# A change to a kernel

A Trainium2 kernel in Tile. Each change is traced through the code before it is run; then its result is given, and at the end why.

## The inputs

From the reference program:

~~~python
D_MODEL = 1024
BATCH = 1
SEQ = 1024
DEPTH = 1
DEC_BATCH = 8
DEC_SEQ = 1
PAST_LEN = 8192
PAGE_SIZE = 128
BRANCH_W = D_MODEL // 2
N_BRANCH = 3
CONV_W = 3
CONV_GROUPS = 8
CHUNK = 128
SGU_HEADS = 8
SGU_HEAD_DIM = BRANCH_W // SGU_HEADS
POOL_WINDOWS = (2, 4, 8, 16)
POOL_GROUPS = len(POOL_WINDOWS)
POOL_GROUP_DIM = BRANCH_W // POOL_GROUPS
POOL_BUF = max(POOL_WINDOWS) - 1
EPS = 1e-6
IN_SIZES = (BRANCH_W, BRANCH_W, BRANCH_W, BRANCH_W,
            BRANCH_W, BRANCH_W, BRANCH_W,
            BRANCH_W, BRANCH_W,
            D_MODEL, D_MODEL, D_MODEL)
IN_COLS = sum(IN_SIZES)
IN_SPLITS = [int(s) for s in np.cumsum(IN_SIZES)[:-1]]
kernel_name = 'hybrid_conv_sgu_pool_decoder_step'
_first_inputs = setup_inputs
_narrow_inputs = setup_inputs
~~~

The reference program's inputs, by name, type and shape:

~~~text
x_prompt: float32 [1, 1024, 1024]
x_sample: float32 [8, 1, 1024]
c_prompt: float32 [1, 1024]
c_sample: float32 [8, 1024]
state_conv: float32 [1, 8, 2, 512]
state_pool: float32 [1, 8, 15, 512]
w_ada: float32 [1, 1024, 3072]
b_ada: float32 [1, 3072]
norm_g: float32 [1, 1024]
w_in: float32 [1, 1024, 7680]
conv_w: float32 [1, 3, 512]
conv_b: float32 [1, 512]
lnv_g: float32 [1, 512]
lnv_b: float32 [1, 512]
sgu_w: float32 [1, 8, 128, 128]
sgu_b: float32 [1, 8, 128]
pool_w: float32 [1, 4, 128, 128]
pool_b: float32 [1, 512]
pool_scale: float32 [1, 512]
w_branch: float32 [1, 3, 512, 1024]
w_out: float32 [1, 1024, 1024]
final_g: float32 [1024]
~~~

## The kernel

This version passes the check below. Parts that the changes do not touch are left out, as marked.

~~~python
from contextlib import ExitStack
import numpy as np
import concourse.bass as bass
import concourse.tile as tile
from concourse import mybir
from concourse._compat import with_exitstack
from concourse.masks import make_identity
F32 = mybir.dt.float32
F32R = mybir.dt.float32r
AF = mybir.ActivationFunctionType
ALU = mybir.AluOpType
AX = mybir.AxisListType
P = 128
D = 1024
W = 512
SEQ = 1024
NS = 8
T = SEQ + NS
CN = 344
NC = T // CN
KD = D // P
KW = W // P
NH = 8
EPS = 1e-6
SLOT = 1040
NSLOT = 47
NG1 = 6
EARLY = 2
HP, HS = SEQ // 2, NS // 2
H = HP + HS
HC = H // 2
GC = ((0, 416, 4), (416, 356, 4), (772, 252, 2), (SEQ, NS, 1))
QC = ((0, 416, 4, None), (416, 360, 4, 96), (776, 256, 2, 252))
OC = ((128, 388, 4), (644, 388, 4), (0, 256, 2))
OE = 128
WIN = (2, 4, 8, 16)
def f32(ap):
    return ap.bitcast(F32)
@with_exitstack
def hybrid_step_kernel(ctx: ExitStack, tc: tile.TileContext, ins, outs):
    nc = tc.nc
    ctx.enter_context(tc.manual_schedule())
    cp = ctx.enter_context(tc.tile_pool(name="const", bufs=1))
    sp = ctx.enter_context(tc.tile_pool(name="slots", bufs=NSLOT))
    sm = ctx.enter_context(tc.tile_pool(name="small", bufs=2))
    pp = ctx.enter_context(tc.tile_pool(name="psum", bufs=8, space=bass.MemoryType.PSUM))
    dp = ctx.enter_context(tc.tile_pool(name="spill", bufs=1, space=bass.MemoryType.DRAM))
    def S(name, cols=SLOT, dt=F32, rows=P):
        return sp.tile([rows, cols], dt, tag="T", name=name)
    def S3(name, a, b, dt=F32):
        return sp.tile([P, a, b], dt, tag="T", name=name)
    def DR(name):
        return dp.tile([P, T], F32, tag=name, name=name)
    def halves(ap):
        return ap.rearrange("p (h t) -> p h t", h=2)
    def samples(ap):
        return halves(ap)[:, :, HP:H]
    def by_half(ap):
        return ap.rearrange("p (h t) -> p h t", h=2)
    def PS(name):
        return pp.tile([P, 512], F32, tag="ps", name=name)
    V, A_, G_, PE, Q = nc.vector, nc.scalar, nc.gpsimd, nc.tensor, nc.sync
    def split(src, hi, lo):
        A_.activation(hi, src, AF.Copy)
        V.tensor_tensor(lo, src, f32(hi), ALU.subtract)
    def newton(r, v, q):
        V.tensor_tensor(q, r, r, ALU.mult)
        V.scalar_tensor_tensor(q, q, -0.5, v, ALU.mult, ALU.mult)
        V.scalar_tensor_tensor(r, q, 1.5, r, ALU.add, ALU.mult)
    def chunk(c):
        return slice(c * CN, (c + 1) * CN)
    pk = cp.tile([P, 8 * 9 + 24 + 16], F32, name="pk")
# ... lines 73 to 77 left out
    ones = cp.tile([P, P], F32, name="ones")
    V.memset(ones, 1.0)
    eps = cp.tile([P, 1], F32, name="eps")
    G_.memset(eps, EPS)
    ident = cp.tile([P, P], F32, name="ident")
    make_identity(nc, ident)
    sel = cp.tile([P, NS], F32, name="sel")
    V.tensor_reduce(sel, ident.rearrange("p (g j) -> p j g", g=4)[:, 0:NS, :], axis=AX.X, op=ALU.add)
    invc = cp.tile([P, 16], F32, name="invc")
    for t in range(16):
        G_.memset(invc[:, t : t + 1], 1.0 / (t + 1))
    sc = cp.tile([P, KD, 32], F32, name="sc")
    V.memset(sc, 0.0)
    warm = cp.tile([P, 1], F32, name="warm")
# ... lines 92 to 94 left out
    b1 = cp.tile([P, KD], F32, name="b1")
    V.tensor_scalar_add(b1, b_ada[:, 8:16], 1.0)
    Ac = cp.tile([P, KD, 9], F32, name="Ac")
    Sc = cp.tile([P, KD, 9], F32, name="Sc")
    gt = cp.tile([P, KD, 9], F32, name="gt")
    hs = cp.tile([P, KD, 32], F32, name="hs")
# ... lines 101 to 104 left out
    xsm = cp.tile([P, KD, NS], F32, name="xsm")
# ... lines 106 to 121 left out
    def load_ada(k):
        t = [S3(f"ada{k}_{h}", 4, 256) for h in range(2)]
        for h in range(2):
            Q.dma_start(t[h], ins["ada"][k, :, 4 * h : 4 * h + 4, :])
        return t
    def load_w1(k):
        t = S(f"w1r{k}", NG1 * P)
        Q.dma_start(t, ins["w1"][k])
        return t
# ... lines 131 to 145 left out
    def add_square(c, k, xk, acc):
        n = QC[c][1]
        if k == 0:
            acc[c] = S(f"sqa{c}", n)
        sq = sm.tile([P, 512], F32, tag="sq", name=f"sq{c}_{k}")[:, :n] if k else acc[c]
        if c == 1:
            A_.activation(sq, xk[k], AF.Square)
        else:
            G_.tensor_tensor(sq, xk[k], xk[k], ALU.mult)
        if k:
            G_.tensor_tensor(acc[c], acc[c], sq, ALU.add)
    def row_sums(ps, sq, n, nb, start, stop):
        bs = n // nb
        for b in range(nb):
            PE.matmul(ps[:bs, b : b + 1], lhsT=sq[:, b * bs : (b + 1) * bs], rhs=ones[:, 0:1], start=start and b == 0,
                      stop=stop, skip_group_check=True)
    def rsqrt_mean(name, ps, n, nb):
        bs = n // nb
        v, r, q = (sm.tile([P, 4], F32, tag=f"rm{i}", name=f"rm{i}{name}")[:bs, :nb] for i in range(3))
        V.tensor_scalar(v, ps[:bs, :nb], 1.0 / D, EPS, ALU.mult, ALU.add)
        A_.activation(r, ps[:bs, :nb], AF.Sqrt, scale=1.0 / D, bias=eps[:bs])
        V.reciprocal(r, r)
        newton(r, v, q)
        dg = S(f"dg{name}", n)
        V.tensor_tensor(dg[:bs].rearrange("p (b t) -> p b t", b=nb),
                        ident[:bs, :bs].rearrange("p (o t) -> p o t", o=1).to_broadcast([bs, nb, bs]),
                        r.rearrange("p (b o) -> p b o", o=1).to_broadcast([bs, nb, bs]), ALU.mult)
        return dg
    def spread(name, dg, n, nb):
        bs = n // nb
        ps = PS(f"sp{name}")
        PE.matmul(ps[:, :n], lhsT=ones[:bs, :], rhs=dg[:bs, :n], start=True, stop=True)
        return ps[:, :n]
    def rstd(c, src):
        n, nb = QC[c][1:3]
        if c:
            ps = PS(f"ss{c}")
            row_sums(ps, src, n, nb, True, True)
            src = ps
        return rsqrt_mean(f"x{c}", src, n, nb)
    def rstd_all(c, dg):
        n, nb = QC[c][1:3]
        ps = spread(f"x{c}", dg, n, nb)
        r = S(f"rB{c}", n)
        A_.activation(r, ps, AF.Copy)
        return r
    def h_norm(c, k):
        m = QC[c][1]
        th = S(f"th{c}_{k}", 2 * m)
        V.tensor_tensor(th[:, :m], xs[c][k], rs_[c], ALU.mult)
        return th
    def h_mod(c, k, th):
        c0, m, _, at_ = QC[c]
        t, h = th[:, :m], th[:, m:]
        if c == 0:
            V.tensor_scalar(h, t, Ac[:, k, 0:1], Sc[:, k, 0:1], ALU.mult, ALU.add)
        else:
            for a, b in ((0, at_), (at_ + HS, m)):
                if a < b:
# ... lines 205 to 211 left out
    def h_lo(c, k, th):
        c0, m = QC[c][:2]
        V.tensor_tensor(hlo[k][:, c0 : c0 + m], th[:, m:], f32(hhi[k][:, c0 : c0 + m]), ALU.subtract)
    def build_h(c, ks):
        th = {}
        n = len(ks)
        for i in range(n + 2):
            if i < n:
                th[i] = h_norm(c, ks[i])
            if 0 <= i - 1 < n:
                h_mod(c, ks[i - 1], th[i - 1])
            if i - 2 >= 0:
                h_lo(c, ks[i - 2], th[i - 2])
    def ada_mm(k, t):
        ps = PS(f"pada{k}")
        for r in range(2):
            for g in range(4):
                kk = 4 * r + g
                PE.matmul(ps[32 * g : 32 * g + 32, :256], lhsT=sc[:, kk, :], rhs=t[r][:, g, :],
                          start=r == 0, stop=r == 1)
        sb = sm.tile([P, 256], F32, tag="adap", name=f"adap{k}")
        A_.activation(sb, ps[:, :256], AF.Copy)
        return sb, ps[:, 256:512]
    def ada_tr(k, sb, ps):
        for h in range(2):
            PE.transpose(ps[:, h * P : (h + 1) * P], sb[:, h * P : (h + 1) * P], ident)
        s = sm.tile([P, 2, 9], F32, tag="adas", name=f"adas{k}")
        V.tensor_reduce(s, ps.rearrange("p (h g j) -> p h j g", h=2, g=4)[:, :, 0:9, :],
                        axis=AX.X, op=ALU.add)
        V.tensor_scalar(Sc[:, k, :], s[:, 0, :], b_ada[:, k : k + 1], None, ALU.add)
        V.tensor_scalar(Ac[:, k, :], s[:, 1, :], b1[:, k : k + 1], norm_g[:, k : k + 1], ALU.add, ALU.mult)
    w1hi, w1lo = [], []
    def split_w1_hi(k):
        w1hi.append(S(f"w1h{k}", NG1 * P, F32R))
        A_.activation(w1hi[k], w1r[k], AF.Copy)
    def split_w1_lo(k):
        w1lo.append(S(f"w1l{k}", NG1 * P, F32R))
        V.tensor_tensor(w1lo[k], w1r.pop(k), f32(w1hi[k]), ALU.subtract)
    def warm_up(n):
        ps = PS("warm") if n else None
        for i in range(n):
            PE.matmul(ps[:, :P], lhsT=ones, rhs=ones, start=True, stop=True)
    warm_up(13)
    x0 = load_x(0)
    Q.dma_start(xsm, ins["xT3"])
    ada = {0: load_ada(0)}
    w1r = {0: load_w1(0)}
# ... lines 259 to 261 left out
    dg0 = rstd(0, ss0)
    sb = {0: ada_mm(0, ada.pop(0))}
    split_w1_hi(0)
    rs_[0] = rstd_all(0, dg0)
    ada_tr(0, *sb[0])
    build_h(0, [0])
    split_w1_lo(0)
    sb[1] = ada_mm(1, ada.pop(1))
    warm_up(5)
    acc1 = [PS(f"g1_{m}") for m in range(NG1)]
    acc_q = {}
    todo = {}
    def at(k, m, f):
        todo.setdefault((k, m), []).append(f)
    slots = [(k, m) for k in range(2, KD) for m in (0, 2, 4)]
    for i in range(KD):
        at(*slots[i + 1], lambda i=i: add_square(1, i, xs[1], acc_q))
        at(5, 3, lambda i=i: add_square(2, i, xs[2], acc_q))
# ... lines 280 to 283 left out
    def mm3(o, k, f, cols, start, stop):
        PE.matmul(o, lhsT=w1hi[k][:, f], rhs=hhi[k][:, cols], start=start, stop=False)
        PE.matmul(o, lhsT=w1hi[k][:, f], rhs=hlo[k][:, cols], start=False, stop=False)
        PE.matmul(o, lhsT=w1lo[k][:, f], rhs=hhi[k][:, cols], start=False, stop=stop)
    for k in range(KD):
        if k + 2 < KD:
# ... lines 290 to 295 left out
        for m in range(NG1):
            f = slice(m * P, (m + 1) * P)
            if m == 0 and k + 1 < KD:
                split_w1_hi(k + 1)
                split_w1_lo(k + 1)
            if m == (k == 0) and k + 1 < KD:
                ada_tr(k + 1, *sb.pop(k + 1))
                build_h(0, [k + 1])
            if m == NG1 // 2:
                if k + 2 < KD:
                    sb[k + 2] = ada_mm(k + 2, ada.pop(k + 2))
            for f_ in todo.get((k, m), ()):
                f_()
            mm3(acc1[m][:, : QC[0][1]], k, f, slice(0, QC[0][1]), k == 0, k == KD - 1)
    jobs = []
    behind = []
    class Job:
        def __init__(self, dma=None, split=None, mm=None, post=None, dur=0.0, ahead=(34.0, 23.0)):
            self.dma, self.split, self.mm, self.post = dma, split, mm, post
            self.dur, self.ahead = dur, ahead
            jobs.append(self)
    def later(cost, f):
        behind.append((cost, f))
    def do_behind(us=None):
        while behind and (us is None or us > 0):
            cost, f = behind.pop(0)
            f()
            if us is not None:
                us -= cost
    def wjob(name, src, parts, kk, rhs, post, share=None, idx=0, ahead=(34.0, 23.0)):
        st = share if share is not None else {}
        def dma():
            if "raw" in st:
                return
            st["raw"] = S(f"{name}r", parts * kk * P)
            Q.dma_start(st["raw"], src)
        def spl():
            if "hi" in st:
                return
            st["hi"] = S(f"{name}h", parts * kk * P, F32R)
            st["lo"] = S(f"{name}l", parts * kk * P, F32R)
            split(st["raw"], st["hi"], st["lo"])
        def mm():
            rhi, rlo = rhs()
            ps = [PS(f"{name}{idx}p{c}") for c in range(NC)]
            for k in range(kk):
                f = slice((idx * kk + k) * P, (idx * kk + k + 1) * P)
                for c in range(NC):
                    PE.matmul(ps[c][:, :CN], lhsT=st["hi"][:, f], rhs=rhi[k][:, chunk(c)], start=k == 0, stop=False)
                for c in range(NC):
                    PE.matmul(ps[c][:, :CN], lhsT=st["hi"][:, f], rhs=rlo[k][:, chunk(c)], start=False, stop=False)
                for c in range(NC):
                    PE.matmul(ps[c][:, :CN], lhsT=st["lo"][:, f], rhs=rhi[k][:, chunk(c)], start=False,
                              stop=k == kk - 1)
            st["ps", idx] = [p[:, :CN] for p in ps]
        Job(dma, spl, mm, lambda: post(st["ps", idx]), dur=kk * NC * 3 * 0.157, ahead=ahead)
    h_ops = lambda: (hhi, hlo)
    n_w = [0]
    def win_job(name, post):
        wjob(name, ins["win"][n_w[0]], 1, KD, h_ops, post)
        n_w[0] += 1
    def evac(dst, ps, func):
        for c in range(NC):
            A_.activation(dst[:, chunk(c)], ps[c], func)
    y_d = {(br, j): DR(f"yd{br}_{j}") for br in range(3) for j in range(KW)}
    sig_d = {(br, m): DR(f"sd{br}_{m}") for br in range(3) for m in range(KD)}
    def finish_y(y, br, j):
        Q.dma_start(y_d[br, j], y)
    tt = {}
    def t_sums(k):
        a, b = S(f"ha{k}", T), S(f"hb{k}", T)
        G_.tensor_tensor(a, f32(hhi[k]), f32(hlo[k]), ALU.add)
        G_.tensor_tensor(b, f32(hhi[k + 4]), f32(hlo[k + 4]), ALU.add)
        if k % 2 == 0:
            tt["f", k // 2] = S3(f"t1f{k}", 2, H)
        t1 = tt["f", k // 2][:, k % 2, :]
        V.tensor_tensor(t1, a[:, H:], a[:, :H], ALU.subtract)
        t3 = b[:, H:]
        V.tensor_tensor(t3, b[:, H:], a[:, H:], ALU.subtract)
        t2 = a[:, :H]
        V.tensor_tensor(t2, t3, a[:, :H], ALU.add)
        t4 = b[:, :H]
        V.tensor_tensor(t4, b[:, :H], t2, ALU.subtract)
        return t3, t2, t4
    def t_split(n, k, t):
        o = tt[n, k] = S3(f"t{n}_{k}", 2, H, F32R)
        split(t, o[:, 0, :], o[:, 1, :])
    def t_jobs(k):
        st = {}
        later(3.0, lambda: st.update(t=t_sums(k)))
        for i, n in enumerate((3, 2, 4)):
            later(0.7, lambda i=i, n=n: t_split(n, k, st["t"][i]))
    def t1_split():
        for k in range(KW):
            split(tt["f", k // 2][:, k % 2, :], hhi[k][:, H:], hlo[k][:, H:])
        del tt["f", 0], tt["f", 1]
    def b_block(n, k, cols):
        if n in ("B11", "T1"):
            c = slice(cols.start + H * (n == "T1"), cols.stop + H * (n == "T1"))
            return hhi[k][:, c], hlo[k][:, c]
        if n in ("B21", "B22"):
            c = slice(cols.start + H * (n == "B22"), cols.stop + H * (n == "B22"))
            return hhi[k + KW][:, c], hlo[k + KW][:, c]
        return tt[n, k][:, 0, cols], tt[n, k][:, 1, cols]
    def pair_jobs(name, n1, n2, post, o1=None, after=None):
        st = {}
        cs = [slice(i * HC, (i + 1) * HC) for i in range(2)]
        def dma():
            for x, n in (("a", n1), ("b", n2)):
                st[x] = S(f"{name}{x}", KD * P)
                Q.dma_start(st[x], ins["win"][n])
        def spl(i, src):
            def f():
                a, b = st["a"], st["b"]
                if i == 1:
                    s = st["s"] = S3(f"{name}s", 2, W)
                    V.tensor_tensor(s[:, 0, :], b[:, :W], b[:, W:], ALU.add)
                    V.tensor_tensor(s[:, 1, :], s[:, 0, :], a[:, :W], ALU.subtract)
                if i == 4:
                    V.tensor_tensor(b[:, :W], a[:, :W], b[:, :W], ALU.subtract)
                if i == 5:
                    V.tensor_tensor(a[:, W:], a[:, W:], st["s"][:, 1, :], ALU.subtract)
                w = st["w", i] = S3(f"{name}w{i}", 2, W, F32R)
                split(src(), w[:, 0, :], w[:, 1, :])
            return f
        def mm(i, bank, blk, start, stop):
            def f():
                w = st["w", i]
                for s in range(2):
                    if start:
                        st[bank, s] = PS(f"{name}{bank}{s}")
                    o = st[bank, s][:, :HC]
                    for k in range(KW):
                        bh, bl = b_block(blk, k, cs[s])
                        f_ = slice(k * P, (k + 1) * P)
                        PE.matmul(o, lhsT=w[:, 0, f_], rhs=bh, start=start and k == 0, stop=False,
                                  skip_group_check=True)
                        PE.matmul(o, lhsT=w[:, 0, f_], rhs=bl, start=False, stop=False, skip_group_check=True)
                        PE.matmul(o, lhsT=w[:, 1, f_], rhs=bh, start=False, stop=stop and k == KW - 1,
                                  skip_group_check=True)
                del st["w", i]
            return f
        def snap(bank, to):
            def f():
                st[to] = S(f"{name}{to}", H)
                for s in range(2):
                    A_.activation(st[to][:, cs[s]], st[bank, s][:, :HC], AF.Copy)
            return f
        def first(half, bank, other):
            def f():
                if "O1" not in st and o1 is None:
                    st["O1"] = S(f"{name}o1", T)
                for s in range(2):
                    ps, x = st[bank, s][:, :HC], st[other][:, cs[s]]
                    if o1 is None:
                        V.tensor_tensor(st["O1"][:, half * H + s * HC : half * H + (s + 1) * HC], ps, x, ALU.add)
                    else:
                        o1(half, s, ps, x)
                    del st[bank, s]
                del st[other]
            return f
        def second():
            st["O2"] = S(f"{name}o2", T)
            for s in range(2):
                V.tensor_tensor(st["O2"][:, H + s * HC : H + (s + 1) * HC], st["B1", s][:, :HC], st["p5"][:, cs[s]],
                                ALU.add)
            del st["p5"]
        def last():
            post(st.pop("O1", None), st.pop("O2"), [st.pop(("B1", s))[:, :HC] for s in range(2)])
            st.clear()
        a = lambda h: (lambda: st["a"][:, h * W : (h + 1) * W])
        b = lambda h: (lambda: st["b"][:, h * W : (h + 1) * W])
        sm_ = lambda h: (lambda: st["s"][:, h, :])
        steps = (
            (a(0), "B1", "B11", True, False, snap("B1", "p1")),
            (sm_(0), "B5", "T1", True, False, snap("B5", "p5")),
            (sm_(1), "B1", 2, False, False, snap("B1", "u2")),
            (a(1), "B2", "B21", True, True, first(0, "B2", "p1")),
            (b(0), "B1", 3, False, False, second),
            (a(1), "B5", "B22", False, True, first(1, "B5", "u2")),
            (b(1), "B1", 4, False, True, last),
        )
        for i, (src, bank, blk, start, stop, do) in enumerate(steps):
            Job(dma if i == 0 else None, spl(i, src), mm(i, bank, blk, start, stop), do, dur=2.85, ahead=(24.0, 6.0))
            if after and i in after:
                after[i]()
    u = [S(f"u{j}", T) for j in range(KW)]
    sgb = [S(f"sgb{j}", T) for j in range(NG1 - KW)]
    def g1_post(c, m, ps):
        c0, n = QC[c][:2]
        if m < KW:
            A_.activation(u[m][:, c0 : c0 + n], ps[:, :n], AF.Gelu_apprx_tanh)
        else:
            A_.activation(sgb[m - KW][:, c0 : c0 + n], ps[:, :n], AF.Silu)
    for m in range(NG1):
        g1_post(0, m, acc1[m])
    def g1_job(c, m0):
        c0, n = QC[c][:2]
        st = {}
        def mm():
            if c == 1:
                if m0 == 2:
                    xs["d2"] = rstd(2, acc_q[2])
                if m0 == 4:
                    rs_[2] = rstd_all(2, xs["d2"])
                    build_h(2, range(KD))
            for m in (m0, m0 + 1):
                st[m] = PS(f"g1_{c}_{m}")
            for k in range(KD):
                for m in (m0, m0 + 1):
                    f = slice(m * P, (m + 1) * P)
                    mm3(st[m][:, :n], k, f, slice(c0, c0 + n), k == 0, k == KD - 1)
        def post():
            for m in (m0, m0 + 1):
                g1_post(c, m, st[m])
            if c == 2 and m0 == 4:
                for j in range(NG1 - KW):
                    later(1.3, lambda j=j: gate_u(j))
        Job(mm=mm, post=post, dur=7.9 if c == 1 else 5.7)
    def gate_u(j):
        V.tensor_tensor(u[j], u[j], sgb[j], ALU.mult)
        sgb[j] = None
    for c in (1, 2):
        for m0 in range(0, NG1, 2):
            g1_job(c, m0)
    bv = {}
    NV = SEQ // P
    vstat = cp.tile([P, NV + 1, 2], F32, name="vstat")
    def bv_dma():
        bv["raw"] = []
        for i in range(4):
            t = S3(f"bvr{i}", 2, W)
            Q.dma_start(t, ins["wbv"][:, 2 * i : 2 * i + 2, :])
            bv["raw"].append(t)
    def bv_split():
        bv["hi"], bv["lo"] = [], []
        for i in range(4):
            bv["hi"].append(S3(f"bvh{i}", 2, W, F32R))
            bv["lo"].append(S3(f"bvl{i}", 2, W, F32R))
            split(bv["raw"][i], bv["hi"][i], bv["lo"][i])
    def bv_dma2():
        bv["g"] = S3("lnv", 2, W)
        Q.dma_start(bv["g"][:, 0, :], ins["lnv_g"].partition_broadcast(P))
        Q.dma_start(bv["g"][:, 1, :], ins["lnv_b"].partition_broadcast(P))
        bv["ws"] = S3("ws", NH, P)
        Q.dma_start(bv["ws"], ins["wsT"])
        G_.affine_select(out=bv["ws"], in_=bv["ws"], pattern=[[0, NH], [1, P]], compare_op=ALU.is_ge,
                         fill=0.0, base=0, channel_multiplier=-1)
        bv["bias"] = S3("sgub", 4, P)
        bv["w00"] = cp.tile([P, 4], F32, name="w00")
        for e in range(2):
            rows = slice(64 * e, 64 * e + 64)
            Q.dma_start(bv["bias"][rows], ins["sgu_b"].rearrange("(g e) t -> e g t", e=2)[e].partition_broadcast(64))
            Q.dma_start(bv["w00"][rows], ins["w00"][e].partition_broadcast(64))
    def bv_job(i):
        st = {}
        c0 = i * P + HS * (i >= NV // 2)
        cols = slice(c0, c0 + P)
        def mm():
            ps = st["ps"] = PS(f"bv{i}")
            for k in range(KD):
                whi, wlo = bv["hi"][k // 2][:, k % 2, :], bv["lo"][k // 2][:, k % 2, :]
                lh, ll = hhi[k][:, cols], hlo[k][:, cols]
                PE.matmul(ps, lhsT=lh, rhs=whi, start=k == 0, stop=False)
                PE.matmul(ps, lhsT=lh, rhs=wlo, start=False, stop=False)
                PE.matmul(ps, lhsT=ll, rhs=whi, start=False, stop=k == KD - 1)
        def post():
            if i % 2 == 0:
                bv["v", i // 2] = S3(f"v{i // 2}", 2, W)
            v_stat(i, bv["v", i // 2][:, i % 2, :], st["ps"], P)
            if i in (3, 7):
                bv["rs", i // 4] = v_rsqrt(i - 3, 4, P)
            if i >= 4:
                v_norm_t(i - 4)
        Job({0: bv_dma2, 2: lambda: small_dma()}.get(i), None, mm, post, dur=5.6, ahead=(6.0, 6.0))
    def v_stat(i, v, ps, n):
        A_.activation(v, ps, AF.Gelu_apprx_tanh)
        b6 = sm.tile([P, 6], F32, tag="bn", name=f"bn{i}")
        V.bn_stats(b6[:n], v)
        V.bn_aggr(vstat[:n, i, :], b6[:n])
    def v_rsqrt(i0, m, n):
        va, rs, q = (sm.tile([P, 4], F32, tag=f"vn{j}", name=f"vn{j}_{i0}")[:n, :m] for j in range(3))
        V.tensor_scalar(va, vstat[:n, i0 : i0 + m, 1], EPS, None, ALU.add)
        A_.activation(rs, va, AF.Sqrt)
        V.reciprocal(rs, rs)
        newton(rs, va, q)
        return rs
    def v_norm(i, v, rs, n):
        V.tensor_scalar(v, v, vstat[:n, i, 0:1], rs, ALU.subtract, ALU.mult)
        V.tensor_tensor(v, v, bv["g"][:n, 0, :], ALU.mult)
        V.tensor_tensor(v, v, bv["g"][:n, 1, :], ALU.add)
    def v_norm_t(i):
        v_norm(i, bv["v", i // 2][:, i % 2, :], bv["rs", i // 4][:, i % 4 : i % 4 + 1], P)
        if i == NV - 1:
            Q.dma_start(outs["v_p"], bv["v", 3][:, 1, :])
    def bvs_mm():
        ps = PS("bvs")
        for r in range(2):
            for g in range(4):
                kk = 4 * r + g
                PE.matmul(ps[32 * g : 32 * g + 32, :], lhsT=hs[:, kk, :], rhs=bv["raw"][kk // 2][:, kk % 2, :],
                          start=r == 0, stop=r == 1)
        bv["vp"] = S("vp", W)
        A_.activation(bv["vp"], ps, AF.Copy)
        bv["raw"] = None
    def bvs_sum():
        bv["ps"] = PS("bvs2")
        PE.matmul(bv["ps"][:NS], lhsT=sel, rhs=bv["vp"], start=True, stop=True)
    def bvs_post():
        bv["vs"] = S("vs", W)[:NS]
        v_stat(NV, bv["vs"], bv["ps"][:NS], NS)
        v_norm(NV, bv["vs"], v_rsqrt(NV, 1, NS), NS)
        Q.dma_start(outs["v_s"], bv["vs"])
    def sgu_job(g):
        st = {}
        def mm():
            for hf in range(2):
                ps = st[hf] = PS(f"mix{g}_{hf}")
                for c in range(4):
                    ch = 4 * hf + c
                    for e in range(2):
                        v = bv["v", ch // 2][:, ch % 2, g * P + 64 * e : g * P + 64 * e + 64]
                        PE.matmul(ps[64 * e : 64 * e + 64, c * P : (c + 1) * P], lhsT=v,
                                  rhs=bv["ws"][:, 2 * g + e, :], start=True, stop=True)
            st["s"] = PS(f"vsT{g}")
            PE.transpose(st["s"][:, :NS], bv["vs"][:, g * P : (g + 1) * P], ident[:NS, :NS])
        def post():
            for hf in range(2):
                m = S(f"mixb{g}_{hf}", 512)
                V.tensor_tensor(m.rearrange("p (c t) -> p c t", c=4), st[hf].rearrange("p (c t) -> p c t", c=4),
                                bv["bias"][:, g : g + 1, :].to_broadcast([P, 4, P]), ALU.add)
                cols = slice(H * hf, H * hf + HP)
                V.tensor_tensor(u[g][:, cols], u[g][:, cols], m, ALU.mult)
            m = sm.tile([P, NS], F32, tag="mixs", name=f"mixs{g}")
            V.tensor_scalar(m, st["s"][:, :NS], bv["w00"][:, g : g + 1], bv["bias"][:, g, 0:1], ALU.mult, ALU.add)
            V.tensor_tensor(samples(u[g]), samples(u[g]), by_half(m), ALU.mult)
            if g < NG1 - KW:
                finish_y(u[g], 1, g)
                u[g] = None
        Job(None, None, mm, post, dur=1.9)
    def bg_job(j):
        def post(ps):
            sgb.append(S(f"sgb{j}", T))
            evac(sgb[j], ps, AF.Silu)
        win_job(f"bg{j}", post)
    def y_b(j):
        gate_u(j)
        finish_y(u[j], 1, j)
        u[j] = None
    pk2 = cp.tile([P, 24], F32, name="pk2")
    stc = cp.tile([P, 4, NS, 2], F32, name="stc")
    stp = cp.tile([P, 4, NS, 15], F32, name="stp")
    cnew_p = cp.tile([P, 4, 2], F32, name="cnew_p")
    cnew_s = cp.tile([P, 4, NS, 2], F32, name="cnew_s")
    pnew_p = cp.tile([P, 4, 15], F32, name="pnew_p")
    pnew_s = cp.tile([P, 4, NS, 15], F32, name="pnew_s")
    conv_w = lambda j, t: pk2[:, 3 * j + t : 3 * j + t + 1]
    conv_b = pk2[:, 12:16]
    pool_b = pk2[:, 16:20]
    pool_s = pk2[:, 20:24]
    def small_dma():
        Q.dma_start(pk2, ins["pk2"])
        Q.dma_start(stc, ins["stc"])
        Q.dma_start(stp, ins["stp"])
        V.tensor_copy(cnew_s[:, :, :, 0], stc[:, :, :, 1])
        V.tensor_copy(pnew_s[:, :, :, 0:14], stp[:, :, :, 1:15])
    def a_pairs(j, n):
        st = {}
# ... lines 664 to 669 left out
            def keep():
                V.tensor_copy(cnew_p[:, j, :], z[:, H + HP - 2 : H + HP])
                V.tensor_copy(cnew_s[:, j, :, 1].rearrange("p (h t) -> p h t", h=2), samples(z))
                st["cv"] = S(f"cv{j}", T)
                V.tensor_scalar(st["cv"], z, conv_w(j, 2), conv_b[:, j : j + 1], ALU.mult, ALU.add)
            def tap(t, s):
                cv = st["cv"]
                zh, ch = halves(z), halves(cv)
                V.scalar_tensor_tensor(ch[:, :, s:HP], zh[:, :, 0 : HP - s], conv_w(j, t), ch[:, :, s:HP], ALU.mult,
                                       ALU.add)
                V.scalar_tensor_tensor(cv[:, H : H + s], z[:, HP - s : HP], conv_w(j, t), cv[:, H : H + s], ALU.mult,
                                       ALU.add)
                V.scalar_tensor_tensor(samples(cv), by_half(stc[:, j, :, t]), conv_w(j, t), samples(cv), ALU.mult,
                                       ALU.add)
# ... lines 684 to 686 left out
        def post_g(ab, ag, ps):
# ... lines 688 to 690 left out
            def gate():
                V.tensor_tensor(ab, ab, st.pop("cv"), ALU.mult)
            def keep():
                V.tensor_tensor(ab, ab, ag, ALU.mult)
                finish_y(ab, 0, j)
                if j == KW - 1:
                    Q.dma_start(outs["conv_p"], cnew_p)
                    Q.dma_start(outs["conv_s"], cnew_s)
# ... lines 699 to 701 left out
    def c_pair(g, n):
        st = {}
        w = WIN[g]
        def o1(half, s, ps, x):
            if "xc" not in st:
                st["xc"] = S(f"xc{g}")
                G_.memset(st["xc"][:, 0:16], 0.0)
                st["xs"] = sm.tile([P, NS], F32, tag="xs", name=f"xs{g}")
            m = HC - HS * s
            c0 = 16 + HP * half + HC * s
            V.tensor_tensor(st["xc"][:, c0 : c0 + m], ps[:, :m], x[:, :m], ALU.add)
            if s:
                V.tensor_tensor(st["xs"][:, HS * half : HS * half + HS], ps[:, m:], x[:, m:], ALU.add)
        def post(_, cg, ps):
            for i in range(2):
                A_.activation(cg[:, i * HC : (i + 1) * HC], ps[i], AF.Silu)
            A_.activation(cg[:, H:], cg[:, H:], AF.Silu)
            st["sg"] = cg
            xc, xs_ = st["xc"], st["xs"]
            box = {"s": xc, "sh": 1}
            def keep():
                V.tensor_copy(pnew_p[:, g, :], xc[:, 16 + SEQ - 15 : 16 + SEQ])
                V.tensor_copy(pnew_s[:, g, :, 14], xs_)
            def double():
                s, sh = box["s"], box["sh"]
                n = S(f"s{g}_{sh}")
                lo = 2 * sh - 1
                V.tensor_tensor(n[:, lo:SLOT], s[:, lo:SLOT], s[:, lo - sh : SLOT - sh], ALU.add)
                box["s"], box["sh"] = n, 2 * sh
            def mean():
                s = box.pop("s")
                pm = st["pm"] = S(f"pm{g}", T)
                V.scalar_tensor_tensor(halves(pm)[:, :, 0:HP], by_half(s[:, 16:SLOT]), 1.0 / w, by_half(xc[:, 16:SLOT]),
                                       ALU.mult, ALU.subtract)
                V.tensor_tensor(pm[:, 0 : w - 1], s[:, 16 : 15 + w], invc[:, 0 : w - 1], ALU.mult)
                V.tensor_tensor(pm[:, 0 : w - 1], pm[:, 0 : w - 1], xc[:, 16 : 15 + w], ALU.subtract)
            def mean_s():
                rd = sm.tile([P, NS], F32, tag="rd", name=f"rd{g}")
                V.tensor_reduce(rd, stp[:, g, :, 16 - w : 15], axis=AX.X, op=ALU.add)
                V.tensor_tensor(rd, rd, xs_, ALU.add)
                V.scalar_tensor_tensor(samples(st["pm"]), by_half(rd), 1.0 / w, by_half(xs_), ALU.mult, ALU.subtract)
                st.pop("xc")
            def split_pm():
                st["hi"] = S(f"pmh{g}", T, F32R)
                st["lo"] = S(f"pml{g}", T, F32R)
                split(st.pop("pm"), st["hi"], st["lo"])
            later(0.3, keep)
            for _ in range(g + 1):
                later(1.3, double)
            later(1.5, mean)
            later(0.5, mean_s)
            later(1.3, split_pm)
        def post_p(ps):
            y = S(f"yc{g}", T)
            for c in range(NC):
                V.tensor_scalar(y[:, chunk(c)], ps[c], pool_b[:, g : g + 1], pool_s[:, g : g + 1], ALU.add, ALU.mult)
            def keep():
                V.tensor_tensor(y, y, st.pop("sg"), ALU.mult)
                finish_y(y, 2, g)
                if g == KW - 1:
                    Q.dma_start(outs["pool_p"], pnew_p)
                    Q.dma_start(outs["pool_s"], pnew_s)
            later(1.3, keep)
        def rhs():
            while "hi" not in st:
                behind.pop(0)[1]()
            return [st["hi"]], [st["lo"]]
        return (f"cx{g}", n, n + 1, post, o1), post_p, rhs
    acc = {}
    mhi, mlo = {}, {}
    def split_merged(m):
        mhi[m] = S(f"mh{m}", T, F32R)
        mlo[m] = S(f"ml{m}", T, F32R)
        split(acc.pop(m), mhi[m], mlo[m])
    def gate_pair(br, i, n):
        def post(g0, g1, ps):
            for c in range(2):
                A_.activation(g1[:, c * HC : (c + 1) * HC], ps[c], AF.Sigmoid)
            A_.activation(g1[:, H:], g1[:, H:], AF.Sigmoid)
            A_.activation(g0, g0, AF.Sigmoid)
            Q.dma_start(sig_d[br, 2 * i], g0)
            Q.dma_start(sig_d[br, 2 * i + 1], g1)
        return f"g{br}_{i}", n, n + 1, post
    yhi, ylo = {}, {}
    def merge_jobs(n, br):
        share = {}
        ys = {}
        def y_dma():
            do_behind()
            for j in range(KW):
                ys[j] = S(f"yr{br}_{j}", T)
                Q.dma_start(ys[j], y_d[br, j])
        def y_split():
            for j in range(KW):
                yhi[br, j] = S(f"yh{br}_{j}", T, F32R)
                ylo[br, j] = S(f"yl{br}_{j}", T, F32R)
                split(ys.pop(j), yhi[br, j], ylo[br, j])
        Job(y_dma, y_split, ahead=(20.0, 8.0))
        for m in range(KD):
            st = {}
            def s_dma(st=st, m=m):
                st["s"] = S(f"sig{br}_{m}", T)
                Q.dma_start(st["s"], sig_d[br, m])
            def post_p(ps, st=st, m=m):
                s = st.pop("s")
                if n == 0:
                    a = acc[m] = S(f"acc{m}", T)
                    for c in range(NC):
                        V.tensor_tensor(a[:, chunk(c)], ps[c], s[:, chunk(c)], ALU.mult)
                else:
                    for c in range(NC):
                        V.tensor_tensor(s[:, chunk(c)], ps[c], s[:, chunk(c)], ALU.mult)
                    V.tensor_tensor(acc[m], acc[m], s, ALU.add)
                if n == 2 and m < EARLY:
                    split_merged(m)
            if m % 2 == 0:
                share = {}
            Job(s_dma, ahead=(11.0, 0.0))
            wjob(f"p{br}_{m // 2}", ins["wbr"][br, m // 2], 2, KW,
                 lambda: ([yhi[br, j] for j in range(KW)], [ylo[br, j] for j in range(KW)]),
                 post_p, share, m % 2, ahead=(14.0, 9.0))
    def gate_job(b):
        st = {}
        def dma():
            st["raw"] = [S3(f"gr{b}_{i}", 2, 512) for i in range(4)]
            for i in range(4):
                Q.dma_start(st["raw"][i], ins["ada_g"][:, 2 * i : 2 * i + 2, 512 * b : 512 * b + 512])
        def mm():
            ps = PS(f"pg{b}")
            for r in range(2):
                for g in range(4):
                    kk = 4 * r + g
                    PE.matmul(ps[32 * g : 32 * g + 32, :], lhsT=sc[:, kk, :], rhs=st["raw"][kk // 2][:, kk % 2, :],
                              start=r == 0, stop=r == 1)
            st["p"] = S(f"gp{b}", 512)
            A_.activation(st["p"], ps, AF.Copy)
            st["raw"] = None
        def mm2():
            ps = PS(f"pgt{b}")
            for i in range(4):
                PE.transpose(ps[:, i * P : (i + 1) * P], st["p"][:, i * P : (i + 1) * P], ident)
            s = sm.tile([P, 4, 9], F32, tag="gs", name=f"gs{b}")
            V.tensor_reduce(s, ps.rearrange("p (f g j) -> p f j g", f=4, g=4)[:, :, 0:9, :], axis=AX.X, op=ALU.add)
            bg = b_ada[:, 16 + 4 * b : 20 + 4 * b].rearrange("p (f o) -> p f o", o=1)
            V.tensor_tensor(gt[:, 4 * b : 4 * b + 4, :], s, bg.to_broadcast([P, 4, 9]), ALU.add)
        Job(dma=dma, mm=mm, dur=2.0, ahead=(12.0, 0.0))
        return lambda: Job(mm=mm2, dur=0.5)
    Job(bv_dma, bv_split, bvs_mm, dur=2.0, ahead=(12.0, 6.0))
    for i in range(NV):
        bv_job(i)
    jobs[-3].post, p_ = (lambda p=jobs[-3].post: (p(), t_jobs(0))), None
    bg_job(NG1 - KW)
    jobs[-1].post = lambda p=jobs[-1].post: (v_norm_t(4), v_norm_t(5), v_norm_t(6), v_norm_t(7), p(), t_jobs(1))
    Job(mm=bvs_sum, post=bvs_post, dur=1.0)
    bg_job(NG1 - KW + 1)
    jobs[-1].post = lambda p=jobs[-1].post: (p(), t_jobs(2), t_jobs(3))
    for g in range(KW):
        sgu_job(g)
        if g >= NG1 - KW:
            jobs[-1].post = lambda p=jobs[-1].post, g=g: (p(), later(1.3, lambda: y_b(g)))
    Job(mm=lambda: t1_split())
    n_w[0] = NG1 - KW
    pairs = []
    for j in range(KW):
        pairs += [(x, None) for x in a_pairs(j, 2 + 4 * j)]
    cj = [c_pair(g, 34 + 2 * g) for g in range(KW)]
    gates = [gate_pair(1, i, 18 + 2 * i) for i in range(KW)] + [gate_pair(0, i, 26 + 2 * i) for i in range(KW)]
    gates += [gate_pair(2, i, 42 + 2 * i) for i in range(KW)]
    pw = {}
    for g in range(KW):
        pairs.append((cj[g][0], None))
        def pw_job(g=g):
            wjob("pw", ins["pw"], 4, 1, cj[g][2], cj[g][1], pw, g, ahead=(14.0, 6.0))
        pairs.append((gates.pop(0), {4: pw_job}))
    pairs += [(x, None) for x in gates]
    for args, after in pairs:
        pair_jobs(*args, after=after)
    merge_jobs(0, 1)
    g2 = [gate_job(0)]
    g2.append(gate_job(1))
    merge_jobs(1, 0)
    for f in g2:
        f()
    merge_jobs(2, 2)
    wo_h, wo_l, xr, oacc = {}, {}, {}, {}
    def split_part(m, cols):
        split(acc[m][:, cols], mhi[m][:, cols], mlo[m][:, cols])
    def split_first(m):
        if m >= EARLY:
            mhi[m] = S(f"mh{m}", T, F32R)
            mlo[m] = S(f"ml{m}", T, F32R)
            split_part(m, slice(0, H))
    def split_rest(m):
        if m >= EARLY:
            split_part(m, slice(H, T))
            del acc[m]
    def o_mm3(o, f, k, cols, start, stop):
        w = slice(f * P, (f + 1) * P)
        PE.matmul(o, lhsT=wo_h[k][:, w], rhs=cols(mhi[k]), start=start, stop=False)
        PE.matmul(o, lhsT=wo_h[k][:, w], rhs=cols(mlo[k]), start=False, stop=False)
        PE.matmul(o, lhsT=wo_l[k][:, w], rhs=cols(mhi[k]), start=False, stop=stop)
    def o_cols(c, ap):
        if c < len(OC) - 1:
            return ap[:, OC[c][0] : OC[c][0] + OC[c][1]]
        return halves(ap)[:, :, 0:OE]
    def o_like(c, ap):
        return ap if c < len(OC) - 1 else by_half(ap)
    def o_job(k):
        st = {}
        def dma():
            st["raw"] = S(f"wor{k}", D)
            Q.dma_start(st["raw"], ins["wo"][k])
        def spl():
            wo_h[k] = S(f"woh{k}", D, F32R)
            wo_l[k] = S(f"wol{k}", D, F32R)
            split(st.pop("raw"), wo_h[k], wo_l[k])
            if k == 1:
                split_first(EARLY)
        def mm():
            if k + EARLY + 1 < KD:
                split_first(k + EARLY + 1)
            for f in range(KD):
                if k == 0:
                    oacc[f] = PS(f"o0_{f}")
                o_mm3(oacc[f][:, : OC[0][1]], f, k, lambda x: o_cols(0, x), k == 0, k == KD - 1)
        def post():
            for f in (2 * k - 4, 2 * k - 3):
                if 0 <= f < KD:
                    xr[f] = S(f"xr{f}", T)
                    Q.dma_start(halves(xr[f])[:, :, 0:HP], by_half(ins["xf"][f, :, 0:SEQ]))
                    Q.dma_start(samples(xr[f]), by_half(ins["xf"][f, :, SEQ:T]))
            split_rest(k)
        Job(dma, spl, mm, post, dur=4.3, ahead=(16.0, 9.5))
    for k in range(KD):
        o_job(k)
    at_us = [0.0]
    for j in jobs:
        at_us.append(at_us[-1] + j.dur)
    ahead = {"dma": 0, "split": 0}
    def run_ahead(i, what, n):
        while ahead[what] < len(jobs):
            j = ahead[what]
            if j > i and at_us[j] - at_us[i] > jobs[j].ahead[n]:
                return
            ahead[what] += 1
            if f := getattr(jobs[j], what):
                f()
    for i, job in enumerate(jobs):
        run_ahead(i, "dma", 0)
        run_ahead(i, "split", 1)
        if job.mm:
            job.mm()
        do_behind(0.45 * job.dur)
        if job.post:
            job.post()
    ssq, yz = {}, {}
    def o_post(c, f, ps):
        n = OC[c][1]
        x = o_cols(c, xr[f])
        ps = o_like(c, ps)
        if c < len(OC) - 1:
            m = n - HS
            V.scalar_tensor_tensor(x[:, :m], ps[:, :m], gt[:, f, 0:1], x[:, :m], ALU.mult, ALU.add)
            t = sm.tile([P, HS], F32, tag="gx", name=f"gx{f}")
            V.tensor_tensor(t, ps[:, m:n], gt[:, f, 1 + HS * c : 1 + HS * c + HS], ALU.mult)
            V.tensor_tensor(x[:, m:], x[:, m:], t, ALU.add)
        else:
            V.scalar_tensor_tensor(x, ps, gt[:, f, 0:1], x, ALU.mult, ALU.add)
        if c == len(OC) - 1 and f in (4, 5):
            yz[f] = S(f"yz{f}", n)
            G_.tensor_scalar(o_like(c, yz[f]), x, final_g[:, f : f + 1], None, ALU.mult)
        if f == 0:
            ssq[c] = S(f"ssq{c}", n)
            A_.activation(o_like(c, ssq[c]), x, AF.Square)
        else:
            sq = sm.tile([P, 512], F32, tag="sq", name=f"osq{c}_{f}")[:, :n]
            A_.activation(o_like(c, sq), x, AF.Square)
            if f < KD - 1:
                V.tensor_tensor(ssq[c], ssq[c], sq, ALU.add)
            else:
                ssq[c] = ssq[c], sq
    def o_norm(c):
        c0, n, nb = OC[c]
        ps = PS(f"ss_o{c}")
        row_sums(ps, ssq[c][0], n, nb, True, False)
        row_sums(ps, ssq[c][1], n, nb, False, True)
        ssq[c] = rsqrt_mean(f"o{c}", ps, n, nb)
    def o_out(c):
        c0, n, nb = OC[c]
        r = spread(f"o{c}", ssq.pop(c), n, nb)
        if c < len(OC) - 1:
            t0 = c0 - HS * c
# ... lines 994 to 1001 left out
        for f0 in (0, 2, 4, 6):
            yo = S3(f"yo{f0}", 2, n)
            for f in range(f0, f0 + 2):
                y = yo[:, f - f0, :]
                if f in yz:
                    G_.tensor_tensor(y, yz[f], rc, ALU.mult)
                else:
                    V.scalar_tensor_tensor(by_half(y), o_cols(c, xr[f]), final_g[:, f : f + 1], by_half(rc), ALU.mult,
                                           ALU.mult)
# ... lines 1011 to 1013 left out
    for f in range(KD):
        o_post(0, f, oacc.pop(f))
    for c in range(1, len(OC)):
        n = OC[c][1]
# ... lines 1018 to 1028 left out
def kernel(x_prompt, x_sample, c_prompt, c_sample, state_conv, state_pool, w_ada, b_ada, norm_g, w_in, conv_w,
# ... lines 1030 to 1040 left out
    def cols(v):
        return v.reshape(-1, P).T
# ... lines 1043 to 1045 left out
    def tiles(c0, n):
        return wk[:, :, c0 : c0 + n * P].reshape(KD, P, n, P).transpose(2, 1, 0, 3)
    off = {n: 512 * i for i, n in enumerate(("ab", "ac", "ah", "ag", "bu", "bv", "bg", "cx", "cg"))}
    off |= {"ma": 4608, "mb": 5632, "mc": 6656}
    t = {n: tiles(off[n], 4) for n in ("ab", "ac", "ah", "ag", "bg", "cx", "cg")}
    t |= {n: tiles(off[n], 8) for n in ("ma", "mb", "mc")}
    order = [t["bg"][j] for j in range(NG1 - KW, KW)]
    for j in range(KW):
        order += [t["ac"][j], t["ah"][j], t["ab"][j], t["ag"][j]]
# ... lines 1055 to 1060 left out
    arrays = {
# ... lines 1062 to 1068 left out
        "w1": np.concatenate([wk[:, :, off["bu"] : off["bu"] + W],
                              wk[:, :, off["bg"] : off["bg"] + NG1 * P - W]], 2),
        "win": np.stack(order).reshape(len(order), P, KD * P),
        "wbv": wk[:, :, off["bv"] : off["bv"] + W].transpose(1, 0, 2),
        "wbr": w_branch.reshape(3, KW, P, 4, 2, P).transpose(0, 3, 2, 4, 1, 5).reshape(3, 4, P, 2 * KW * P),
# ... lines 1074 to 1081 left out
    }
    arrays |= {f"xT{i}": xk[c0 : c0 + n].transpose(2, 1, 0) for i, (c0, n, _) in enumerate(GC)}
    arrays = {f"in_{n}": asc(a) for n, a in arrays.items()}
    shapes = {"y": (KD, P, T), "conv_p": (P, 4, 2), "conv_s": (P, 4, NS, 2), "pool_p": (P, 4, 15),
              "pool_s": (P, 4, NS, 15), "v_p": (P, W), "v_s": (NS, W)}
    nc = _bacc.Bacc("TRN2", target_bir_lowering=False, num_devices=1)
    ins = {n[3:]: nc.dram_tensor(n, a.shape, mybir.dt.from_np(a.dtype), kind="ExternalInput").ap()
           for n, a in arrays.items()}
    outs = {n: nc.dram_tensor(f"out_{n}", s, F32, kind="ExternalOutput").ap() for n, s in shapes.items()}
    with tile.TileContext(nc) as tc:
        hybrid_step_kernel(tc, ins, outs)
    r = _run(nc, [arrays], core_ids=[0]).results[0]
    r = {n: r[f"out_{n}"] for n in shapes}
# ... lines 1095 to 1106 left out
~~~

## The check

Each version is built for the chip and then run in the instruction-level simulator with its race detector on. The run must end, and the outputs must be finite and agree with the reference within bounds. A version can fail by a data race, a semaphore race, a deadlock, NaN or inf, wrong values, a read of memory that it has not written, or a refusal by the build. The simulator fills memory that was never written with NaN and refuses most reads of bytes that still belong to an earlier tile. Tile gives a tile its slot at its first write; tiles of one tag take their slots in the order in which the code first writes them, while other ready work may be reordered; a deadlock over slots is found when the kernel is built.

## Change 1, to the kernel above

~~~diff
--- before.py
+++ after.py
@@ -351,8 +351,8 @@
         Job(dma, spl, mm, lambda: post(st["ps", idx]), dur=kk * NC * 3 * 0.157, ahead=ahead)
     h_ops = lambda: (hhi, hlo)
     n_w = [0]
-    def win_job(name, post):
-        wjob(name, ins["win"][n_w[0]], 1, KD, h_ops, post)
+    def win_job(name, post, ahead):
+        wjob(name, ins["win"][n_w[0]], 1, KD, h_ops, post, ahead=ahead)
         n_w[0] += 1
     def evac(dst, ps, func):
         for c in range(NC):
@@ -397,30 +397,30 @@
             c = slice(cols.start + H * (n == "B22"), cols.stop + H * (n == "B22"))
             return hhi[k + KW][:, c], hlo[k + KW][:, c]
         return tt[n, k][:, 0, cols], tt[n, k][:, 1, cols]
-    def pair_jobs(name, n1, n2, post, o1=None, after=None):
+    def pair_jobs(name, n1, n2, post, o1=None, after=None, early_b21=False):
         st = {}
         cs = [slice(i * HC, (i + 1) * HC) for i in range(2)]
         def dma():
             for x, n in (("a", n1), ("b", n2)):
                 st[x] = S(f"{name}{x}", KD * P)
                 Q.dma_start(st[x], ins["win"][n])
-        def spl(i, src):
+        def spl(blk, src):
             def f():
                 a, b = st["a"], st["b"]
-                if i == 1:
+                if blk == "T1":
                     s = st["s"] = S3(f"{name}s", 2, W)
                     V.tensor_tensor(s[:, 0, :], b[:, :W], b[:, W:], ALU.add)
                     V.tensor_tensor(s[:, 1, :], s[:, 0, :], a[:, :W], ALU.subtract)
-                if i == 4:
+                if blk == 3:
                     V.tensor_tensor(b[:, :W], a[:, :W], b[:, :W], ALU.subtract)
-                if i == 5:
+                if blk == "B22":
                     V.tensor_tensor(a[:, W:], a[:, W:], st["s"][:, 1, :], ALU.subtract)
-                w = st["w", i] = S3(f"{name}w{i}", 2, W, F32R)
+                w = st["w", blk] = S3(f"{name}w{blk}", 2, W, F32R)
                 split(src(), w[:, 0, :], w[:, 1, :])
             return f
-        def mm(i, bank, blk, start, stop):
+        def mm(bank, blk, start, stop):
             def f():
-                w = st["w", i]
+                w = st["w", blk]
                 for s in range(2):
                     if start:
                         st[bank, s] = PS(f"{name}{bank}{s}")
@@ -433,7 +433,7 @@
                         PE.matmul(o, lhsT=w[:, 0, f_], rhs=bl, start=False, stop=False, skip_group_check=True)
                         PE.matmul(o, lhsT=w[:, 1, f_], rhs=bh, start=False, stop=stop and k == KW - 1,
                                   skip_group_check=True)
-                del st["w", i]
+                del st["w", blk]
             return f
         def snap(bank, to):
             def f():
@@ -466,7 +466,7 @@
         a = lambda h: (lambda: st["a"][:, h * W : (h + 1) * W])
         b = lambda h: (lambda: st["b"][:, h * W : (h + 1) * W])
         sm_ = lambda h: (lambda: st["s"][:, h, :])
-        steps = (
+        steps = [
             (a(0), "B1", "B11", True, False, snap("B1", "p1")),
             (sm_(0), "B5", "T1", True, False, snap("B5", "p5")),
             (sm_(1), "B1", 2, False, False, snap("B1", "u2")),
@@ -474,9 +474,11 @@
             (b(0), "B1", 3, False, False, second),
             (a(1), "B5", "B22", False, True, first(1, "B5", "u2")),
             (b(1), "B1", 4, False, True, last),
-        )
+        ]
+        if early_b21:
+            steps.insert(1, steps.pop(3))
         for i, (src, bank, blk, start, stop, do) in enumerate(steps):
-            Job(dma if i == 0 else None, spl(i, src), mm(i, bank, blk, start, stop), do, dur=2.85, ahead=(24.0, 6.0))
+            Job(dma if i == 0 else None, spl(blk, src), mm(bank, blk, start, stop), do, dur=2.85, ahead=(24.0, 6.0))
             if after and i in after:
                 after[i]()
     u = [S(f"u{j}", T) for j in range(KW)]
@@ -637,7 +639,7 @@
         def post(ps):
             sgb.append(S(f"sgb{j}", T))
             evac(sgb[j], ps, AF.Silu)
-        win_job(f"bg{j}", post)
+        win_job(f"bg{j}", post, ahead=(18.0, 12.0))
     def y_b(j):
         gate_u(j)
         finish_y(u[j], 1, j)
@@ -816,10 +818,10 @@
                     split_merged(m)
             if m % 2 == 0:
                 share = {}
-            Job(s_dma, ahead=(11.0, 0.0))
+            Job(s_dma, ahead=(17.0, 0.0))
             wjob(f"p{br}_{m // 2}", ins["wbr"][br, m // 2], 2, KW,
                  lambda: ([yhi[br, j] for j in range(KW)], [ylo[br, j] for j in range(KW)]),
-                 post_p, share, m % 2, ahead=(14.0, 9.0))
+                 post_p, share, m % 2, ahead=(18.0, 12.0))
     def gate_job(b):
         st = {}
         def dma():
@@ -872,10 +874,11 @@
         pairs.append((cj[g][0], None))
         def pw_job(g=g):
             wjob("pw", ins["pw"], 4, 1, cj[g][2], cj[g][1], pw, g, ahead=(14.0, 6.0))
-        pairs.append((gates.pop(0), {4: pw_job}))
+        pairs.append((gates.pop(0), None))
+        pairs.append((gates.pop(0), {0: pw_job}))
     pairs += [(x, None) for x in gates]
-    for args, after in pairs:
-        pair_jobs(*args, after=after)
+    for i, (args, after) in enumerate(pairs):
+        pair_jobs(*args, after=after, early_b21=i == 0)
     merge_jobs(0, 1)
     g2 = [gate_job(0)]
     g2.append(gate_job(1))
@@ -941,10 +944,13 @@
     def run_ahead(i, what, n):
         while ahead[what] < len(jobs):
             j = ahead[what]
-            if j > i and at_us[j] - at_us[i] > jobs[j].ahead[n]:
+            f = getattr(jobs[j], what)
+            if f and j > i and at_us[j] - at_us[i] > jobs[j].ahead[n]:
                 return
+            if what == "split":
+                run_ahead(j, "dma", 0)
             ahead[what] += 1
-            if f := getattr(jobs[j], what):
+            if f:
                 f()
     for i, job in enumerate(jobs):
         run_ahead(i, "dma", 0)
~~~

### Trace

1. Hunks in order.
 - `win_job` takes `ahead` and passes it to `wjob`.
 - `pair_jobs` keys splits and weights by `blk` instead of `i`, and gains `early_b21`.
 - `steps` becomes a list, with B21 optionally moved to index 1.
 - `bg_job` uses ahead (18, 12). `s_dma` uses 17. The merge `wjob` uses (18, 12).
 - `pw_job` moves to `{0: pw_job}` on a second gate pair per g.
 - `run_ahead` no longer stops at a job lacking the stage, and a split scan calls `run_ahead(j, "dma", 0)`. This alters the first-write order in tag "T" (47 slots).

2. Keys by `blk`. The seven blocks are "B11", "T1", 2, "B21", 3, "B22", 4, all distinct. The old indices 1, 4, 5 had blocks "T1", 3, "B22", which are exactly the new tests. `st["w", blk]` cannot collide with `st["B1", s]`. This closes.

3. Does early B21 read something not yet made?
 - `steps.insert(1, steps.pop(3))` gives B11, B21, T1, 2, 3, B22, 4.
 - B21 reads `a(1)`, which only the "B22" split overwrites, later.
 - `first(0, "B2", "p1")` needs `st["p1"]`, set by `snap("B1", "p1")` in the post of step 0.
 - `b_block("B21")` reads `hhi[k + KW]`, which `t1_split` does not write.
 - Bank B1 stays open from B11 to block 4. B2 opens with its own `PS` tile, hence its own bank, so no `start` clears B1's bits. The Trainium skill's PSUM page limits such clearing to one bank.

4. Do the gate counts hold? `gates` has 4 + 4 + 4 = 12 entries. Two pops for each of four g take 8, and `pairs += [(x, None) for x in gates]` adds 4. `pw_job` for g runs inside the second gate, after c pair g. Its `rhs` drains `behind` until "hi" exists. `y_d[2, 3]` is written before `merge_jobs(2, 2)`, whose `y_dma` first calls `do_behind()`. All `sig_d` stores come before the merges in list order. Nothing is found here.

5. `run_ahead` by hand at i = 0.
 - Jobs 0 to 2 are g1 with c = 1 (7.9 each) and jobs 3 to 5 are c = 2 (5.7 each). None has a dma or split.
 - Job 6 is `Job(bv_dma, bv_split, bvs_mm, dur=2.0, ahead=(12.0, 6.0))`.
 - `at_us` is 0, 7.9, 15.8, 23.7, 29.4, 35.1, 40.8, then 42.8 for bv_job(0).
 - Direct dma scan: 0 to 5 are skipped; at 6, 40.8 > 12, so it returns.
 - Split scan: j = 0 to 5 have no split, so `f and ...` is false and each calls `run_ahead(j, "dma", 0)`.
 - At j = 4, 40.8 − 29.4 = 11.4, not above 12, so `bv_dma` runs now. At j = 5, bv_dma2 is 7.7 away, above 6, so it stops.
 - At j = 6 the split is 40.8 away and the scan returns.

 The old code reached `bv_dma` only at i = 4. Now its four `S3(f"bvr{i}", 2, W)` tiles are first written before job 0.

6. Can four early slots starve job 2? Its `mm`, with c = 1 and m0 = 4, calls `rs_[2] = rstd_all(2, ...)` and `build_h(2, range(KD))`. Tiles of tag "T" live there:
 - `hhi` and `hlo`: 16. Their allocation is in unprinted lines, but 16 tiles of 4128 bytes cannot lie beside 47 × 4160 = 195,520 bytes in about 208 KiB, so they use slots.
 - `w1hi` and `w1lo`: 16, still read by jobs 2 to 5.
 - `u`: 4, and `sgb`: 2, written by `g1_post(0, ...)`.
 - `xs[2]`: eight pieces of 256 columns, four per 1040-column slot, so 2. `load_x` is partly left out, and this number rests on width.
 - `rs_[2]`: 1. `acc_q[2]` and dg are finished by then.
 - `bvr`: 4.

 The sum is 45, leaving 2 slots.

7. How many `th` tiles must live together? In `build_h`, iteration i = 0 writes th[0]. Iteration 1 writes th[1] and modifies th[0]. Iteration 2 first does `th[i] = h_norm(c, ks[i])`, then `h_mod` on 1, and only then `h_lo(c, ks[0], th[0])`. Three tiles are needed before th[0] is released, so 45 + 3 = 48 against 47. The old order had 41 + 3 = 44.

8. Can any slot come free while h_norm(2, 2) waits?
 - It is `V.tensor_tensor(th[:, :m], ...)` on the Vector queue, and the Trainium skill states that this queue is strict FIFO.
 - th[0]'s last reader, `h_lo`, is a later Vector instruction.
 - The first `xs[2]` tile is released only after h_norm at k = 3, also later on Vector.
 - `w1` and `hhi` are read by matmuls of jobs 2 to 5, and those of jobs 3 to 5 (c = 2) read columns that `build_h` has still to write.
 - `u` and `sgb` wait for `gate_u`, after job 5.
 - `bvr` waits for `bvs_mm` in job 6.

 Every release stands behind the waiting instruction, provided code order is kept as `tc.manual_schedule()` suggests. If h_lo of k = 0 could be moved ahead of h_norm(2, 2), the cycle would open; the printed lines do not settle that.

9. Could the bvr tiles take their slots after th instead? Tiles of one tag are first written in code order, and the bvr DMAs precede every th of c = 2. They therefore hold their slots, which answers the question against the kernel.

10. Remaining places. At i = 5 the split scan runs `bv_split`, then passes bv_jobs 0 to 7, whose nested scans issue `bv_dma2`, `small_dma` and, from j = 14 at 82.0, both bg loads (87.6, and 99.904 at distance 17.904 ≤ 18). This exceeds 47 for a while, but job 5's matmuls do not wait on those tiles and release 16 `w1` slots, so this one clears. DRAM reloads `y_d` and `sig_d` for branches 1 and 0 stay behind their stores because the later jobs with splits keep the scan bounded.

11. Weighing: reordered blocks, gates and keys hold. The fault met first is the slot cycle in `build_h(2)`, 48 live tiles against `NSLOT = 47`, which the build would report as a deadlock. It depends on the inferred two `xs[2]` slots and on Vector code order, so some doubt remains. The forecast is a deadlock.

Verdict before the run: it deadlocks (chance of passing: 39 in 100).

### Result

The version deadlocked.

~~~text
DeadlockException: Deadlock detected!
Tile th2_2_979 (needed by I-980, InstTensorTensor from kernel.py::195) is waiting for a slot of tag 'T' of pool 'slots' (bufs=47); all of that tag's slots are held by bvr0_840, bvr1_842, bvr2_844, bvr3_846, hhi0_114, hhi1_115, hhi2_116, hhi3_117, hhi4_118, hhi5_119, hhi6_120, hhi7_121, hlo0_122, hlo1_123, hlo2_124, hlo3_125, hlo4_126, hlo5_127, hlo6_128, hlo7_129, rB2_968, sgb0_824, sgb1_825, th2_0_970, th2_1_972, u0_820, u1_821, u2_822, u3_823, w1h0_231, w1h1_279, w1h2_337, w1h3_395, w1h4_450, w1h5_509, w1h6_574, w1h7_657, w1l0_248, w1l1_281, w1l2_339, w1l3_397, w1l4_452, w1l5_511, w1l6_576,  [cut]
If the tiles on a line above must be live at the same time, raise bufs= for their tag or give some of them another tag.
  line 1097, in kernel: with tile.TileContext(nc) as tc:
~~~

## Trying a fix

Steps 5 to 8 found this: th2_2_979 at I-980 is the third th tile, while bvr0_840 to bvr3_846 and rB2_968 hold slots among 47. The list is cut before any xs tile. The nested call's base j is the fault, so that call goes.

~~~diff
--- before.py
+++ after.py
@@ -948,6 +948,4 @@
             if f and j > i and at_us[j] - at_us[i] > jobs[j].ahead[n]:
                 return
-            if what == "split":
-                run_ahead(j, "dma", 0)
             ahead[what] += 1
             if f:
~~~

The direct scan loads bvr at i = 4, where 40.8 - 29.4 = 11.4, after build_h(2). Loads still precede their splits: bg lies over 33 beyond bv_job(2), and every later load reach is at least 12.0, the largest split reach. The new risk is a second slot shortage, from the merge splits and sigma loads that now run further ahead, or from pool halves held across a whole gate pair. Hand counts there reach about 42 to 47 of 47, so doubt remains. Chance of passing: 76 in 100.

The patched version passed the check.

The run confirms that the slot cycle is gone and that no second shortage shows in this check; the patched version was not run on a chip. The patch cures the fault. The skipping scan, early B21, the wider reaches and the moved `pw_job` stay. Given up are loads issued early by a split scan and its built-in guard that a load precedes its split. That order now rests on the reaches. No hunk was tested alone.

## Why change 1 failed

Tiles that hold slots of one tag while a later first write waits must include at least one that can be released by work that does not itself wait for that write. Here the Vector queue's order and the first-write order of tag `T` forbid it: 43 slots besides `xs[2]`, likely two for `xs[2]`, and three `th` make 48.

Before the change, the split scan issued no loads and every load distance was measured from the job being run, so `bv_dma` came at i = 4, after `build_h(2)`. The message and the code's emission order decide it.

On a chip. The build stops while the instructions are being ordered, so no program exists and nothing reaches a chip.

The trace in hindsight. The forecast was right. Steps 5 to 7 decided it.

Step 10, "from j = 14 at 82.0, both bg loads", is false: the first is reached at j = 12, at 70.8, where 87.6 − 70.8 = 16.8 ≤ 18; only the second waits for j = 14. Step 10 also gives `bv_dma2` to the nested scans of the bv_jobs; job 6's own nested scan issues it, before `bv_split`, since 42.8 − 40.8 = 2.0 ≤ 6.

The two `xs[2]` slots in step 6 rested on left-out lines; the message leaves room for them. The result settles step 8's doubt about moving `h_lo` ahead. Step 10's later overrun in the failing version was not reached, and the patched version does not issue those loads that early.

To carry over. When a prefetch scan is changed to skip jobs lacking a stage or to start a nested scan, recompute at which job each load is now emitted, from which base time, and recount the live tiles of its tag at the tightest later point.
